# A change to a kernel

A Trainium2 kernel in Tile for eight cores. Each change is traced through the code before it is run; then its result is given, and at the end why.

## The inputs

From the reference program:

~~~python
D_MODEL = 1024
BATCH = 1
SEQ = 256
DEPTH = 1
MIX_WIDTH = D_MODEL
HEAD_DIM = 64
RWKV_WIDTH = MIX_WIDTH // 2
RWKV_HEADS = RWKV_WIDTH // HEAD_DIM
MOBA_WIDTH = MIX_WIDTH - RWKV_WIDTH
MOBA_HEADS = MOBA_WIDTH // HEAD_DIM
DECAY_LORA = 64
ICLR_LORA = 64
GATE_LORA = 128
DECAY_SCALE = math.exp(-0.5)
GN_EPS = 64e-5
MOBA_BLOCK = 256
MOBA_TOPK = 3
MOBA_Q_CHUNK = 32
MEM_LEN = 256
XATTN_HEADS = 4
XATTN_HEAD_DIM = D_MODEL // XATTN_HEADS
D_FF = 4 * D_MODEL
NORM_EPS = 1e-6
RWKV_IN = 3 * RWKV_WIDTH + DECAY_LORA + ICLR_LORA + GATE_LORA
MOBA_IN = 3 * MOBA_WIDTH
IN_WIDTH = RWKV_IN + MOBA_IN
kernel_name = "hymba_rwkv7_moba_xattn_sqrelu"
_drawn_inputs = setup_float32
def setup_float32(seed: int = 0) -> dict:
    key = jax.random.key(0)
    ks = jax.random.split(key, 26)
    L = DEPTH
    f32 = jnp.float32
    nrm = lambda k, shape, s: jax.random.normal(k, shape, f32) * s
    return {
        "x": nrm(ks[0], (BATCH, SEQ, D_MODEL), 1.0),
        "mem": nrm(ks[1], (BATCH, MEM_LEN, D_MODEL), 1.0),
        "norm_mix": 1.0 + nrm(ks[2], (L, D_MODEL), 0.02),
        "w_in": nrm(ks[3], (L, D_MODEL, IN_WIDTH), D_MODEL ** -0.5),
        "rwkv_mu": jax.random.uniform(ks[4], (L, RWKV_IN), f32),
        "rwkv_w0": jax.random.uniform(ks[5], (L, RWKV_WIDTH), f32, -3.0, 1.0),
        "rwkv_w_up": nrm(ks[6], (L, DECAY_LORA, RWKV_WIDTH), 0.1 * DECAY_LORA ** -0.5),
        "rwkv_a0": nrm(ks[7], (L, RWKV_WIDTH), 0.1),
        "rwkv_a_up": nrm(ks[8], (L, ICLR_LORA, RWKV_WIDTH), 0.1 * ICLR_LORA ** -0.5),
        "rwkv_g_up": nrm(ks[9], (L, GATE_LORA, RWKV_WIDTH), GATE_LORA ** -0.5),
        "rwkv_k_k": 0.85 + nrm(ks[10], (L, RWKV_WIDTH), 0.02),
        "rwkv_k_a": 1.0 + nrm(ks[11], (L, RWKV_WIDTH), 0.02),
        "rwkv_r_k": nrm(ks[12], (L, RWKV_HEADS, HEAD_DIM), 0.1),
        "rwkv_ln_w": 1.0 + nrm(ks[13], (L, RWKV_WIDTH), 0.02),
        "rwkv_ln_b": nrm(ks[14], (L, RWKV_WIDTH), 0.01),
        "w_mix_out": nrm(ks[15], (L, MIX_WIDTH, D_MODEL), MIX_WIDTH ** -0.5),
        "norm_xattn": 1.0 + nrm(ks[16], (L, D_MODEL), 0.02),
        "norm_mem": 1.0 + nrm(ks[17], (L, D_MODEL), 0.02),
        "w_xq": nrm(ks[18], (L, D_MODEL, D_MODEL), D_MODEL ** -0.5),
        "w_xkv": nrm(ks[19], (L, D_MODEL, 2 * D_MODEL), D_MODEL ** -0.5),
        "w_xo": nrm(ks[20], (L, D_MODEL, D_MODEL), D_MODEL ** -0.5),
        "norm_ffn": 1.0 + nrm(ks[21], (L, D_MODEL), 0.02),
        "w_ff1": nrm(ks[22], (L, D_MODEL, D_FF), D_MODEL ** -0.5),
        "w_ff2": nrm(ks[23], (L, D_FF, D_MODEL), D_FF ** -0.5),
        "norm_final": 1.0 + nrm(ks[24], (D_MODEL,), 0.02),
    }
def setup_float32(seed=0):
    import zlib
    import numpy as np
    out = dict(_drawn_inputs(seed))
    spreads = {}
    factors = {'norm_mix': 3.729,
     'rwkv_w_up': 8.0,
     'rwkv_a0': 3.055,
     'rwkv_a_up': 3.557,
     'rwkv_k_k': 200.0,
     'rwkv_k_a': 6.699,
     'rwkv_ln_w': 49.143,
     'rwkv_ln_b': 172.425,
     'norm_xattn': 8.0,
     'norm_mem': 8.0,
     'norm_ffn': 16.98,
     'norm_final': 23.547}
    for name, (base, spread) in spreads.items():
        noise = np.random.default_rng([zlib.crc32(name.encode()), seed]).standard_normal(out[name].shape)
        drawn = base * np.exp(spread * noise) if base else spread * noise
        out[name] = __import__('jax').numpy.asarray(drawn.astype(out[name].dtype))
    for name, factor in factors.items():
        out[name] = (out[name] * factor).astype(out[name].dtype)
    return out
def setup_inputs():
    return {k: jnp.asarray(v).astype(jnp.bfloat16) for k, v in setup_float32(0).items()}
~~~

## The kernel

This version passes the check below. Parts that the changes do not touch are left out, as marked.

~~~python
import contextlib
import math
import numpy as np
import ml_dtypes
from concourse import mybir, bass
from concourse.libnrt import PhysicalAddress, get_dma_mask_from_physical, logical_to_physical_core_id
from concourse.kernels.custom_comms.operand import DstId, remote_transfer
BF = mybir.dt.bfloat16
F32 = mybir.dt.float32
ACT = mybir.ActivationFunctionType
ALU = mybir.AluOpType
AX = mybir.AxisListType
GROUPS = [list(range(8))]
EPS = 1e-6
GN_EPS = 64e-5
SDEC = 0.5 * math.exp(-0.5)
def input_shard_spec():
    a = ("core_a", "core_b", "hbm")
    return {
        "rwkv_w0": (None, a),
        "rwkv_w_up": (None, None, a),
        "rwkv_a0": (None, a),
# ... lines 23 to 34 left out
def _consts():
# ... lines 36 to 39 left out
    def blk(n):
        return (i[:, None] // n == i[None, :] // n).astype(np.float32)
    def lev(l):
        return up * (blk(2 ** l) - blk(2 ** (l - 1)))
# ... lines 44 to 52 left out
    bf = ml_dtypes.bfloat16
    return eye.astype(bf), eye, late.astype(bf), f
def kernel(tc, ins, outs):
    nc = tc.nc
# ... lines 57 to 62 left out
    with tc.sbuf_pool(name="sb", bufs=1) as sb, tc.psum_pool(name="psp", bufs=4) as pp, \
            tc.psum_pool(name="psq", bufs=2) as pq_, tc.psum_pool(name="psm", bufs=2) as pm_:
        def S(shape, dt, name):
            return sb.tile(shape, dt, name=name)
        def PS(name, dt=F32):
            return pp.tile([128, 512 if dt == F32 else 1024], dt, name=name, tag="ps")
        def PX(name, dt=F32):
            return pq_.tile([128, 512 if dt == F32 else 1024], dt, name=name, tag="px")
        def PM(name, dt=F32):
            return pm_.tile([128, 512 if dt == F32 else 1024], dt, name=name, tag="pm")
        mm = nc.tensor.matmul
        TT = nc.vector.tensor_tensor
        TS = nc.vector.tensor_scalar
        STT = nc.vector.scalar_tensor_tensor
# ... lines 77 to 87 left out
        wh = {}
        def load_head(nm, base):
            wh[nm] = S([128, 8, 64], BF, "w_" + nm)
            nc.sync.dma_start(
                out=wh[nm][:],
                in_=w_in[0, :, bass.ds(pid * 64 + base, 64)].rearrange("(k p) n -> p k n", p=128))
        nc.sync.dma_start(out=xt[:, 0, :], in_=ins["x"][0, 0:128, :])
# ... lines 95 to 161 left out
        def load_kv(i, w):
            return nc.sync.dma_start(
                out=w[:],
                in_=ins["w_xkv"][0, :, bass.ds(hd * 256 + 1024 * i, 256)].rearrange("(k p) n -> p k n", p=128))
        def load_xo(d):
            return nc.sync.dma_start(
                out=wxo[:, d],
                in_=ins["w_xo"][0, 128 * d:128 * d + 128, :].rearrange("p (j b c) -> p j (b c)", j=4, b=2)[
                    :, :, bass.ds((pid % 2) * 128, 128)])
# ... lines 171 to 186 left out
        def load_gain(n):
            g = S([128, 256], BF, "g_" + n)
            src = ins[n][0] if n != "norm_final" else ins[n]
            for j in range(4):
                nc.sync.dma_start(
                    out=g[32 * j:32 * j + 32, :], in_=src[256 * j:256 * j + 256].unsqueeze(0).broadcast_to([32, 256]))
            gains[n] = g
# ... lines 194 to 196 left out
        def after(d, inst):
            tc.add_manual_dep(
                d.ins, inst.ins.name,
                mybir.DependencyInfo(mybir.DependencyClass.Sync, mybir.DependencyReason.DATA), reason="dma order")
        def col(t, i):
            return t[:, i:i + 1]
        ET = mybir.EngineType
        sched = tc.manual_schedule(engines={ET.PE, ET.DVE, ET.Activation, ET.Pool})
        sched.__enter__()
        def heat(n, after=None, width=256):
            with tc.issue_after(after.ins) if after is not None else contextlib.nullcontext():
                pw = PX("pwarm")
                for _ in range(n):
                    mm(pw[:, 0:width], lhsT=warm[:, 0:128], rhs=warm[:, 0:width], start=True, stop=True)
        def powm(x, name, n):
            r = S([128, n], F32, name)
            nc.gpsimd.tensor_tensor(out=r[:], in0=x, in1=nhalf[:, 0:n], op=ALU.pow)
            return r
        heat(16)
        psn = PS("psn", BF)
        nc.tensor.transpose(psn[:, 0:8], nmix[:], ident[0:8, 0:8])
# ... lines 218 to 225 left out
        def x_rs(b):
            TS(out=msx[:, b:b + 1], in0=ssx[:, b:b + 1], scalar1=1.0 / 1024, scalar2=EPS, op0=ALU.mult, op1=ALU.add)
            nc.gpsimd.tensor_tensor(out=rsx[:, b:b + 1], in0=msx[:, b:b + 1], in1=nhalf[:, 0:1], op=ALU.pow)
        pts = []
        for k in range(8):
            pt = (PS if k < 4 else PX if k < 6 else PM)(f"x_pt{k}", BF)
            pts.append(pt)
            for b in range(2):
                nc.tensor.transpose(pt[:, 128 * b:128 * b + 128], xt[:, b, 128 * k:128 * k + 128], ident[:])
            if k < 6:
                TS(out=uT[:, k, 1:257], in0=pt[:, 0:256], scalar1=col(gT, k), scalar2=None, op0=ALU.mult)
            else:
                act(out=uT[:, k, 1:257], in_=pt[:, 0:256], func=ACT.Copy, scale=col(gT, k))
            if k == 0:
# ... lines 240 to 244 left out
        nc.gpsimd.tensor_copy(out=aupbd[64:128, 64:128], in_=aupbd[0:64, 0:64])
        heat(6)
        def zcp(w, name, PS=PS):
            ps = PS("z_" + name)
            for k in range(8):
                for c in range(2):
                    mm(ps[64 * c:64 * c + 64, 0:129], lhsT=w[:, k, :], rhs=uT[:, k, 128 * c:128 * c + 129],
                       start=(k == 0), stop=(k == 7))
            return ps
        def mix_a(ps, n, rst, name):
            zs = S([128, n + 1], F32, "zs_" + name)
            TT(out=zs[:], in0=ps[:, 0:n + 1], in1=rst[:, 0:n + 1], op=ALU.mult)
            return zs
        def mix_b(zs, i, n, dt, name):
            t = S([128, n], F32, "mt_" + name)
            m = S([128, n], dt, "m_" + name)
            act(out=t[:], in_=zs[:, 1:n + 1], func=ACT.Copy, scale=col(OM, i))
            return t, m
        def mix_c(zs, tm, i, n):
            t, m = tm
            STT(out=m[:], in0=zs[:, 0:n], scalar=col(P, i), in1=t[:], op0=ALU.mult, op1=ALU.add)
            return m
        pz_k = zcp(wh["k"], "k")
        prs = PX("prs")
        for b in range(2):
            mm(prs[:, 128 * b:128 * b + 128], lhsT=rsx[:, b:b + 1].broadcast_to([128, 128]), rhs=identf[:],
               start=True, stop=True)
        psp_ = PX("pspar", BF)
        nc.tensor.transpose(psp_[:, 0:9], prow[:], ident[0:9, 0:9])
        P = S([128, 13], F32, "P")
        OM = S([128, 13], F32, "OM")
        HP = S([128, 13], F32, "HP")
        C0 = S([128, 1], F32, "C0")
        nc.vector.tensor_copy(out=rscp[64:128, 0:129], in_=prs[64:128, 127:256])
        nc.scalar.copy(out=rscp[0:64, 1:129], in_=prs[0:64, 0:128])
        nc.vector.tensor_copy(out=P[:, 0:9], in_=psp_[:, 0:9])
        nc.gpsimd.tensor_scalar(out=OM[:, 0:5], in0=P[:, 0:5], scalar1=-1.0, scalar2=1.0, op0=ALU.mult, op1=ALU.add)
        nc.gpsimd.tensor_scalar(out=HP[:, 5:9], in0=P[:, 5:9], scalar1=0.5, scalar2=None, op0=ALU.mult)
        nc.gpsimd.tensor_scalar(out=C0[:], in0=HP[:, 8:9], scalar1=-1.0, scalar2=1.0, op0=ALU.mult, op1=ALU.add)
        nc.scalar.copy(out=rsf[:, 1:257], in_=prs[:, 0:256])
        pz_wd = zcp(wl[:, :, 0:64], "wd")
        pz_ad = zcp(wl[:, :, 64:128], "ad")
# ... lines 287 to 295 left out
        mtad = mix_b(zs_ad, 4, 128, BF, "ad")
        pz_r = zcp(wh["r"], "r", PM)
        nc.gpsimd.tensor_copy(out=prow2[0:3, 64:128], in_=prow2[0:3, 0:64])
        psp2 = PS("pspar2", BF)
        nc.tensor.transpose(psp2[:, 0:4], prow2[:], ident[0:4, 0:4])
        nc.vector.tensor_copy(out=P[:, 9:13], in_=psp2[:, 0:4])
        nc.gpsimd.tensor_scalar(
            out=OM[:, 12:13], in0=P[:, 12:13], scalar1=-1.0, scalar2=1.0, op0=ALU.mult, op1=ALU.add)
        pgd = PX("psgd")
        def gd_mm(ks):
            for k in ks:
                mm(pgd[:, 0:257], lhsT=wl[:, k, 128:256], rhs=uT[:, k, :], start=(k == 0), stop=(k == 7))
        gd_mm(range(0, 3))
        G = {}
        def spread2_a(src, name, a, b, op0, op1, fill=None):
            p2 = PS(name + "_p2")
            mm(p2[:, 0:2], lhsT=src, rhs=obd[:, 0:128:64], start=True, stop=True)
            if fill is not None:
                fill()
            x = S([128, 2], F32, name + "_x")
            TS(out=x[:], in0=p2[:, 0:2], scalar1=a, scalar2=b, op0=op0, op1=op1)
            return powm(x[:], name + "_r", 2)
        def spread2_b(r, name):
            pb = PS(name + "_pb")
            for c in range(2):
                G["last"] = mm(pb[64 * c:64 * c + 64, 0:128], lhsT=r[:, c:c + 1].broadcast_to([128, 64]),
                               rhs=identf[:], start=True, stop=True)
            return pb
        rkk = spread2_a(sq[:], "kk", 1e-24, 1.0, ALU.max, ALU.mult, lambda: gd_mm(range(3, 6)))
        twd = S([128, 128], BF, "twd")
        act(out=twd[:], in_=mwd[:], func=ACT.Tanh)
        mad = mix_c(zs_ad, mtad, 4, 128)
        psw = PS("psw")
        mm(psw[:, 0:128], lhsT=wupbd[:], rhs=twd[:], start=True, stop=True)
        psa = PS("psa")
        mm(psa[:, 0:128], lhsT=aupbd[:], rhs=mad[:], start=True, stop=True)
        gd_mm(range(6, 8))
        th = S([128, 128], F32, "th")
        act(out=th[:], in_=psw[:, 0:128], func=ACT.Tanh, scale=0.5, bias=col(HP, 5))
        zs_r = mix_a(pz_r, 128, rscp, "r")
        ta = S([128, 128], F32, "ta")
        act(out=ta[:], in_=psa[:, 0:128], func=ACT.Tanh, scale=0.5, bias=col(HP, 6))
        inv = spread2_b(rkk, "kk")
        pz_v = zcp(wh["v"], "v", PM)
        nc.vector.tensor_tensor_scan(
            out=cs[:, 1:129], data0=ones[:], data1=th[:], initial=0.0, op0=ALU.add, op1=ALU.add)
        EW = S([128, 129], F32, "EW")
        EWi = S([128, 128], F32, "EWi")
        act(out=EW[:], in_=cs[:], func=ACT.Exp, scale=-SDEC)
        act(out=EWi[:], in_=cs[:, 1:129], func=ACT.Exp, scale=SDEC)
        mtr = mix_b(zs_r, 0, 128, F32, "r")
        kkn = S([128, 128], F32, "kkn")
        STT(out=kkn[:], in0=mk[:], scalar=col(P, 7), in1=inv[:, 0:128], op0=ALU.mult, op1=ALU.mult)
        b2 = S([128, 128], F32, "b2")
        STT(out=b2[:], in0=ta[:], scalar=1.0, in1=kkn[:], op0=ALU.add, op1=ALU.mult)
        ar = S([128, 2, 128], BF, "ar")
        STT(out=ar[:, 0, :], in0=kkn[:], scalar=-1.0, in1=EW[:, 0:128], op0=ALU.mult, op1=ALU.mult)
        be = S([128, 128], BF, "be")
        TT(out=be[:], in0=b2[:], in1=EWi[:], op=ALU.mult)
        zs_v = mix_a(pz_v, 128, rscp, "v")
        mtv = mix_b(zs_v, 2, 128, F32, "v")
        gdr = S([128, 257], F32, "gdr")
        nc.scalar.copy(out=gdr[:], in_=pgd[:, 0:257])
        ka = S([128, 128], F32, "ka")
        nc.gpsimd.tensor_scalar(out=ka[:], in0=ta[:], scalar1=col(HP, 8), scalar2=C0[:], op0=ALU.mult, op1=ALU.add)
        kp = S([128, 128], F32, "kp")
        nc.gpsimd.tensor_tensor(out=kp[:], in0=mk[:], in1=ka[:], op=ALU.mult)
        kap = S([128, 128], BF, "kap")
        nc.gpsimd.tensor_tensor(out=kap[:], in0=kp[:], in1=EWi[:], op=ALU.mult)
        zs_gd = S([128, 257], F32, "zs_gd")
        nc.gpsimd.tensor_tensor(out=zs_gd[:], in0=gdr[:], in1=rsf[:], op=ALU.mult)
        Z1, M, RB, RA = [None] * 2, [None] * 2, [None] * 2, [None] * 2
        pas, AKRK = [], []
        for c in range(2):
            s = slice(64 * c, 64 * c + 64)
            pa = PS(f"pa{c}")
            mm(pa[:, 128:256], lhsT=be[s, :], rhs=ar[s, 0, :], start=True, stop=True)
            i_pa = mm(pa[:, 0:128], lhsT=ar[s, 0, :], rhs=be[s, :], start=True, stop=True)
            pas.append(pa)
        pka = []
        for c in range(2):
            s = slice(64 * c, 64 * c + 64)
            pk = PX(f"pka{c}")
            pka.append(pk)
            mm(pk[:, 0:128], lhsT=kap[s, :], rhs=ar[s, 0, :], start=True, stop=True)
            AKRK.append(S([128, 2, 128], BF, f"akrk_{c}"))
            RA[c] = S([128, 64 * (c + 1)], BF, f"rai_{c}")
        pmn = PM("pmn", BF)
        nc.tensor.transpose(pmn[:, 0:24], grow[:], ident[0:24, 0:24])
        gall = S([128, 24], F32, "gall")
        pqk = PM("pqk")
        def qk_mm(ks):
            for k in ks:
                mm(pqk[:, 0:256], lhsT=wmqk[:, k, :, :], rhs=uT[:, k, 1:257], start=(k == 0), stop=(k == 7))
        qk_mm(range(0, 3))
        for c in range(2):
            z = S([128, 128], BF, f"z1_{c}")
            TT(out=z[:], in0=pas[c][:, 128:256], in1=m_z1, op=ALU.mult)
            Z1[c] = z
            m = S([128, 128], BF, f"mi_{c}")
            TT(out=m[:], in0=pas[c][:, 0:128], in1=m_lo, op=ALU.mult)
            M[c] = m
        mv = mix_c(zs_v, mtv, 2, 128)
        nc.scalar.copy(out=gall[:], in_=pmn[:, 0:24])
        mtgd, mgd = mix_b(zs_gd, 12, 256, F32, "gd")
        mug = S([128, 256], F32, "mug")
        nc.gpsimd.tensor_scalar(out=mug[:], in0=zs_gd[:, 0:256], scalar1=col(P, 12), scalar2=None, op0=ALU.mult)
        nc.gpsimd.tensor_tensor(out=mgd[:], in0=mug[:], in1=mtgd[:], op=ALU.add)
        bks = S([128, 2, 128], BF, "bks")
        nc.gpsimd.tensor_scalar(
            out=bks[:, 1, :], in0=kap[:], scalar1=EW[:, 128:129], scalar2=None, op0=ALU.mult)
        nc.gpsimd.tensor_scalar(
            out=bks[:, 0, :], in0=be[:], scalar1=EW[:, 128:129], scalar2=0.5, op0=ALU.mult, op1=ALU.mult)
        glw = S([128, 128], F32, "glw")
        bg = S([128, 128], F32, "bg")
        bv = S([128, 128], F32, "bv")
        bon = S([128, 128], BF, "bon")
        sg = S([128, 256], BF, "sg")
# ... lines 414 to 418 left out
        def gate1():
            act(out=tg[:], in_=mgd[:], func=ACT.Tanh, scale=0.5)
        def gate0():
            nc.gpsimd.tensor_scalar(out=kp[:], in0=kp[:], scalar1=col(P, 9), scalar2=None, op0=ALU.mult)
            nc.gpsimd.tensor_tensor(out=bon[:], in0=mr[:], in1=kp[:], op=ALU.mult)
        def gate1p():
            nc.gpsimd.tensor_scalar(out=sg[:], in0=tg[:], scalar1=0.5, scalar2=0.5, op0=ALU.mult, op1=ALU.add)
        def gate2():
            pg = PS("psg")
            for c in range(2):
                mm(pg[64 * c:64 * c + 64, 0:128], lhsT=gup[:], rhs=sg[:, 128 * c:128 * c + 128],
                   start=True, stop=True)
            mm(pg[:, 128:256], lhsT=obd, rhs=bon[:], start=True, stop=True)
            G["pg"] = pg
        gb = S([128, 256], F32, "gb")
        def gate3():
            act(out=glw[:], in_=G["pg"][:, 0:128], func=ACT.Copy, scale=col(P, 10))
        def gate4():
            nc.scalar.copy(out=gb[:], in_=G["pg"][:, 0:256])
        def gate5():
            nc.gpsimd.tensor_tensor(out=bv[:], in0=gb[:, 128:256], in1=mv[:], op=ALU.mult)
            nc.gpsimd.tensor_scalar(out=bv[:], in0=bv[:], scalar1=col(P, 11), scalar2=None, op0=ALU.add)
            nc.gpsimd.tensor_tensor(out=bg[:], in0=bv[:], in1=gb[:, 0:128], op=ALU.mult)
        rs8 = S([128, 2], F32, "rs8")
        nc.gpsimd.tensor_scalar(out=rs8[:], in0=rsx[:], scalar1=0.125, scalar2=None, op0=ALU.mult)
        def moba_q():
            nc.scalar.copy(out=mq[:], in_=pqk[0:64, 0:256])
        def moba_k():
            TT(out=mkk[:], in0=pqk[64:128, 0:256], in1=rsf[64:128, 1:257], op=ALU.mult)
        def moba_v():
            pmv = PS("pmv")
            for b in range(2):
                for k in range(8):
                    mm(pmv[:, 64 * b:64 * b + 64], lhsT=uT[:, k, 1 + 128 * b:129 + 128 * b], rhs=wmv[:, k, :],
                       start=(k == 0), stop=(k == 7))
            G["pmv"] = pmv
        def moba_ve():
            for b in range(2):
                act(out=mvt[:, b, :], in_=G["pmv"][:, 64 * b:64 * b + 64], func=ACT.Copy, scale=col(rsx, b))
        A = [dict(), dict()]
# ... lines 459 to 461 left out
        def att1():
            pss = PS("pss")
            for b in (1, 0):
                w = 128 * (b + 1)
                A[b]["ps"] = pss[:, 0:256] if b else pss[:, 256:384]
                mm(A[b]["ps"], lhsT=mq[:, 128 * b:128 * b + 128], rhs=mkk[:, 0:w], start=True, stop=True)
        def att2(b):
            w = 128 * (b + 1)
            A[b]["sc"] = sc = S([128, w], F32, f"sc{b}")
            TT(out=sc[:], in0=A[b]["ps"], in1=caus2[:, 256 - w:256], op=ALU.add)
        def att2m(b):
            mx = S([128, 1], F32, f"mx{b}")
            nc.vector.tensor_reduce(out=mx[:], in_=A[b]["sc"][:], axis=AX.X, op=ALU.max, negate=True)
            A[b]["mx"] = mx8 = S([128, 1], F32, f"mx8{b}")
            TT(out=mx8[:], in0=mx[:], in1=rs8[:, b:b + 1], op=ALU.mult)
        def att3(b):
            w = 128 * (b + 1)
            A[b]["pe"] = pe = S([128, w], BF, f"pe{b}")
            A[b]["sm"] = sm = S([128, 1], F32, f"sm{b}")
            act(out=pe[:], in_=A[b]["sc"][:], func=ACT.Exp, bias=A[b]["mx"][:], scale=rs8[:, b:b + 1], accum_out=sm[:])
        def att3n(b):
            w = 128 * (b + 1)
            ri = S([128, 1], F32, f"ri{b}")
            nc.vector.reciprocal(out=ri[:], in_=A[b]["sm"][:])
            A[b]["pn"] = pn = S([128, w], BF, f"pn{b}")
            TS(out=pn[:], in0=A[b]["pe"][:], scalar1=ri[:], scalar2=None, op0=ALU.mult)
        def att4t(b):
            w = 128 * (b + 1)
            ppt = PX(f"ppt{b}", BF)
            for i in range(b + 1):
                nc.tensor.transpose(ppt[:, 128 * i:128 * i + 128], A[b]["pn"][:, 128 * i:128 * i + 128], ident[:])
            A[b]["ppt"] = ppt
        def att4e(b):
            w = 128 * (b + 1)
            ppt = A[b]["ppt"]
            A[b]["pT"] = pT = S([128, w], BF, f"pT{b}")
            nc.scalar.copy(out=pT[:], in_=ppt[:, 0:w])
        def att5(b):
            po = PS(f"po{b}")
            for i in range(b + 1):
                mm(po[64:128, 0:128], lhsT=mvt[:, i, :], rhs=A[b]["pT"][:, 128 * i:128 * i + 128],
                   start=(i == 0), stop=(i == b))
            nc.scalar.copy(out=ysend[64:128, 128 * b:128 * b + 128], in_=po[64:128, 0:128])
        gM = gall[:, 0:8]
        gT2 = {n: gall[:, 8 + 8 * i:16 + 8 * i].rearrange("p (j h) -> p h j", h=2)
               for i, n in enumerate(("norm_xattn", "norm_ffn"))}
        mT = S([128, 8, 256], BF, "mT")
        rsmf = S([128, 256], F32, "rsmf")
        VO = S([128, 2, 512], BF, "VO")
        KV = {"K": S([128, 2, 256], BF, "KT"), "V": S([128, 2, 256], BF, "VT")}
# ... lines 512 to 515 left out
        def mem_sq(b):
            for h in range(2):
                s = slice(512 * h, 512 * h + 512)
                nc.gpsimd.tensor_tensor(out=msq[:, s], in0=memt[:, b, s], in1=memt[:, b, s], op=ALU.mult)
        def mem_add():
            w = 512
            while w >= 128:
                o = ms128[:] if w == 128 else msq[:, 0:w]
                nc.gpsimd.tensor_tensor(out=o, in0=msq[:, 0:w], in1=msq[:, w:2 * w], op=ALU.add)
                w //= 2
        def mem_r0():
            junk = S([128, 1024], BF, "mjunk")
            act(out=junk[:], in_=memt[:, 0, :], func=ACT.Square, accum_out=ssm[:, 0:1])
        def mem_r():
            nc.vector.tensor_reduce(out=ssm[:, 1:2], in_=ms128[:], axis=AX.X, op=ALU.add)
            ms = S([128, 2], F32, "msm")
            TS(out=ms[:], in0=ssm[:], scalar1=1.0 / 1024, scalar2=EPS, op0=ALU.mult, op1=ALU.add)
            nc.gpsimd.tensor_tensor(out=rsm[:], in0=ms[:], in1=nhalf[:], op=ALU.pow)
        mpt = {}
        def mem_tp(k):
            mpt[k] = pt = PM(f"m_pt{k}", BF)
            for b in range(2):
                nc.tensor.transpose(pt[:, 128 * b:128 * b + 128], memt[:, b, 128 * k:128 * k + 128], ident[:])
        def mem_te(k):
            pt = mpt[k]
            if k % 2:
                act(out=mT[:, k, :], in_=pt[:, 0:256], func=ACT.Copy, scale=col(gM, k))
            else:
                TS(out=mT[:, k, :], in0=pt[:, 0:256], scalar1=col(gM, k), scalar2=None, op0=ALU.mult)
        def mem_rs():
            pms = PS("pms")
            for b in range(2):
                mm(pms[:, 128 * b:128 * b + 128], lhsT=rsm[:, b:b + 1].broadcast_to([128, 128]), rhs=identf[:],
                   start=True, stop=True)
            nc.scalar.copy(out=rsmf[:], in_=pms[:, 0:256])
        kvp = {}
        def kv_mm(nm, d):
            w = wxk if nm == "K" else wxv
            kvp[nm, d] = pk_ = (PX if nm == "K" else PM)(f"p{nm}{d}")
            for k in range(8):
                mm(pk_[:, 0:256], lhsT=w[:, k, 128 * d:128 * d + 128], rhs=mT[:, k, :], start=(k == 0), stop=(k == 7))
        def kv_ev(nm, d):
            if nm == "V":
                (nc.scalar.copy if d else nc.vector.tensor_copy)(out=KV[nm][:, d, :], in_=kvp[nm, d][:, 0:256])
                return
            TT(out=KV[nm][:, d, :], in0=kvp[nm, d][:, 0:256], in1=rsmf[:], op=ALU.mult)
        def vo_p(mb):
            pv_ = PM(f"pVO{mb}")
            for d in range(2):
                mm(pv_[:], lhsT=KV["V"][:, d, 128 * mb:128 * mb + 128], rhs=wxo[:, d].rearrange("p j c -> p (j c)"),
                   start=(d == 0), stop=(d == 1))
            act(out=VO[:, mb, :], in_=pv_[:], func=ACT.Copy, scale=col(rsm, mb))
        IZs, RAs = {}, {0: RA}
        def lower(l):
            nonlocal M
            nM = [None] * 2
            IZs[l + 1] = [None] * 2
            for c in range(2):
                pA = PS(f"pA{c}_{l}")
                mm(pA[:, 0:128], lhsT=ident[:], rhs=ident[:], start=True, stop=False)
                if l == 1:
                    mm(pA[:, 0:128], lhsT=M[c][:], rhs=ident[:], start=False, stop=False)
                    mm(pA[:, 0:128], lhsT=M[c][:], rhs=Z1[c][:], start=False, stop=True)
                else:
                    mm(pA[:, 0:128], lhsT=M[c][:], rhs=IZs[l][c][:], start=False, stop=True)
                IZs[l + 1][c] = S([128, 128], BF, f"iz{c}_{l + 1}")
                TT(out=IZs[l + 1][c][:], in0=pA[:, 0:128], in1=late[:, 4 + l + 1, :], op=ALU.mult)
                if l < 6:
                    pB = PS(f"pB{c}_{l}")
                    if l == 1:
                        mm(pB[:, 0:128], lhsT=ident[:], rhs=M[c][:], start=True, stop=False)
                        mm(pB[:, 0:128], lhsT=Z1[c][:], rhs=M[c][:], start=False, stop=True)
                    else:
                        mm(pB[:, 0:128], lhsT=IZs[l][c][:], rhs=M[c][:], start=True, stop=True)
                    nM[c] = S([128, 128], BF, f"m{c}_{l}")
                    nc.scalar.copy(out=nM[c][:], in_=pB[:, 0:128])
            M = nM
        def right(l):
            RAs[l] = [None] * 2
            for c in range(2):
                w = 64 * (c + 1)
                src = RAs[l - 1][c]
                pC = PX(f"pC{c}_{l}")
                if l == 1:
                    mm(pC[:, 0:w], lhsT=ident[:], rhs=src[:], start=True, stop=False)
                    G["c"] = mm(pC[:, 0:w], lhsT=Z1[c][:], rhs=src[:], start=False, stop=True)
                else:
                    G["c"] = mm(pC[:, 0:w], lhsT=IZs[l][c][:], rhs=src[:], start=True, stop=True)
                RAs[l][c] = S([128, w], BF, f"ra{c}_{l}")
                if c == 0:
                    nc.vector.tensor_copy(out=RAs[l][c][:], in_=pC[:, 0:w])
                else:
                    G["ra"] = nc.scalar.copy(out=RAs[l][c][:], in_=pC[:, 0:w])
        lower(1)
        psv = PM("psv")
        mm(psv[:, 0:128], lhsT=mv[:], rhs=cbd, start=True, stop=True)
        mm(psv[:, 128:256], lhsT=ar[:, 0, :], rhs=ident[:], start=True, stop=True)
        Vt = S([128, 2, 64], BF, "Vt")
        nc.scalar.copy(out=Vt[:], in_=psv[:, 0:128].rearrange("p (a b) -> p a b", b=64))
        nc.scalar.copy(out=RA[1][:, 64:128], in_=psv[:, 192:256])
        for c in range(2):
            TT(out=AKRK[c][:, 0, :], in0=pka[c][:, 0:128], in1=m_k[:, 0, :], op=ALU.mult)
        lower(2)
        qk_mm(range(3, 6))
        p0 = PX("pr")
        for c in range(2):
            mm(p0[:, 64 * c:64 * c + 64], lhsT=AKRK[c][:, 0, :], rhs=Vt[:, c, :], start=True, stop=True)
        for c in range(2):
            nc.scalar.copy(out=RA[c][:, 0:64], in_=p0[:, 64 * c:64 * c + 64])
        mr = mix_c(zs_r, mtr, 0, 128)
        lower(3)
# ... lines 627 to 636 left out
        right(3)
        pkr = [PM(f"pkr{c}") for c in range(2)]
        for c in range(2):
            s = slice(64 * c, 64 * c + 64)
# ... lines 641 to 649 left out
        bkt = S([128, 2, 64], BF, "bkt")
        nc.scalar.copy(out=bkt[:], in_=pbk[:, 0:256].rearrange("p (a b) -> p a b", b=128)[:, :, 0:64])
        att1()
        att2(1)
        right(5)
        gate2()
        att2(0)
        att2m(1)
        mem_add()
        right(6)
        gate3()
        for c in range(2):
            rb = S([128, 128], BF, f"rb_{c}")
            TT(out=rb[:], in0=pkr[c][:, 128:256], in1=m_rb, op=ALU.mult)
            RB[c] = rb
        right(7)
        gate4()
        gate5()
        att3(1)
        for c in range(2):
            TT(out=AKRK[c][:, 1, :], in0=pkr[c][:, 0:128], in1=m_k[:, 1, :], op=ALU.mult)
        RA = RAs[7]
        pst = PS("pst")
        mm(pst[64:128, 0:64], lhsT=bkt[:, 1, :], rhs=Vt[:, 0, :], start=True, stop=False)
        mm(pst[64:128, 0:64], lhsT=bkt[:, 0, :], rhs=RA[0][:], start=False, stop=True)
        ph = PS("ph")
        mm(ph[64:128, 0:128], lhsT=RA[1][:, 64:128], rhs=RB[1][:], start=True, stop=True)
        py = PX("py")
        mm(py[0:64, 0:128], lhsT=Vt[:, 0, :], rhs=AKRK[0][:, 1, :], start=True, stop=False)
        mm(py[0:64, 0:128], lhsT=RA[0][:], rhs=RB[0][:], start=False, stop=True)
        mm(py[64:128, 0:128], lhsT=Vt[:, 1, :], rhs=AKRK[1][:, 1, :], start=True, stop=False)
        mm(py[64:128, 0:128], lhsT=RA[1][:, 0:64], rhs=RB[1][:], start=False, stop=False)
        ST = S([128, 64], BF, "ST")
        nc.vector.tensor_copy(out=ST[64:128, :], in_=pst[64:128, 0:64])
        HT = S([128, 128], BF, "HT")
        TT(out=HT[64:128, :], in0=ph[64:128, 0:128], in1=ar[64:128, 1, :], op=ALU.add)
        moba_v()
        mm(py[64:128, 0:128], lhsT=ST[64:128, :], rhs=HT[64:128, :], start=False, stop=True)
        att2m(0)
        ysq = S([128, 128], BF, "ysq")
        act(out=ysq[:], in_=py[:, 0:128], func=ACT.Square)
        att3(0)
        att3n(1)
        rgn = spread2_a(ysq[:], "gn", 1.0 / 64, GN_EPS, ALU.mult, ALU.add)
        att4t(1)
        heat(4)
        yg = S([128, 128], F32, "yg")
        TT(out=yg[:], in0=py[:, 0:128], in1=glw[:], op=ALU.mult)
        moba_ve()
        att4e(1)
        att3n(0)
        att4t(0)
        att5(1)
        heat(3)
        yrs = spread2_b(rgn, "gn")
        att4e(0)
        yn = S([128, 128], F32, "yn")
        TT(out=yn[:], in0=yg[:], in1=yrs[:, 0:128], op=ALU.mult)
        att5(0)
        for c in range(2):
            s = slice(64 * c, 64 * c + 64)
            i_ys = TT(out=ysend[0:64, 128 * c:128 * c + 128], in0=yn[s, :], in1=bg[s, :], op=ALU.add)
        mem_r0()
        for k in range(2):
            mem_tp(k)
        heat(6)
        for k in range(2):
            mem_te(k)
        yall = S([128, 8, 32], BF, "yall")
        with tc.collective(replica_groups=GROUPS, shared_outs=[yall[:]], sems=1) as cc:
            inc = cc.remote_dma_broadcast_einops(
                yall[:], ysend[:].rearrange("p (s f) -> p s f", f=32),
                remote_sem=cc.sems[0], rearrange="R p S f -> S p R f")
            cc.wait_inc(cc.sems[0], inc, acquire=[yall[:]])
        after(nc.sync.dma_start(
            out=wf1[:, 0:4], in_=ins["w_ff1"][0].rearrange("(k p) n -> p k n", p=128)[:, 0:4]), i_ys)
        def project(lhs, w, name):
            ps = PS("pj_" + name)
            for k in range(8):
                for j in range(4):
                    G["pj"] = mm(ps[32 * j:32 * j + 32, 0:256], lhsT=lhs(k), rhs=w[:, k, 256 * j:256 * j + 256],
                                 start=(k == 0), stop=(k == 7))
            return ps
        def mean_sq(h, name, out=None):
            junk = S([128, 256], BF, name + "_j")
            part = S([128, 1], F32, name + "_part")
            act(out=junk[:], in_=h[:], func=ACT.Square, accum_out=part[:])
            pt = PS(name + "_pt")
            mm(pt[:, 0:1], lhsT=gmat, rhs=part[:], start=True, stop=True)
            ms = None
            if out is None:
                ms = S([128, 1], F32, name + "_ms")
                out = ms[:]
            TS(out=out, in0=pt[:, 0:1], scalar1=1.0 / 1024, scalar2=EPS, op0=ALU.mult, op1=ALU.add)
            return ms
        def turned(src, name):
            pt = PS(name + "_ptr", BF)
            for hh in range(2):
                G["last"] = nc.tensor.transpose(
                    pt[:, 128 * hh:128 * hh + 128], src[:, 128 * hh:128 * hh + 128], ident[:])
            return pt
        def gained(o, src, n, hh):
            TT(out=o[:, hh].rearrange("p (j t) -> p j t", t=32), in0=src.rearrange("p (j t) -> p j t", t=32),
               in1=gT2[n][:, hh, :].unsqueeze(2).broadcast_to([128, 4, 32]), op=ALU.mult)
        flag = S([128, 2], BF, "flag")
        i_y = nc.gpsimd.tensor_copy(out=flag[:, 0:1], in_=yall[:, 0, 0:1])
        pm = project(lambda k: yall[:, k, :], wmix, "mix")
        for k in range(2, 5):
            mem_tp(k)
        h1b = S([128, 256], BF, "h1b")
        TT(out=h1b[:], in0=pm[:, 0:256], in1=xres[:], op=ALU.add)
        mem_te(3)
        h1 = S([128, 256], F32, "h1")
        TT(out=h1[:], in0=pm[:, 0:256], in1=xres[:], op=ALU.add)
        hpay = S([128, 2, 128], BF, "hpay")
        pht = PS("h_ptr", BF)
        for hh in range(2):
            nc.tensor.transpose(pht[:, 128 * hh:128 * hh + 128], h1b[:, 128 * hh:128 * hh + 128], ident[:])
        for hh in range(2):
            gained(hpay, pht[:, 128 * hh:128 * hh + 128], "norm_xattn", hh)
        ms1 = mean_sq(h1, "n1")
        mem_te(2)
        mem_te(4)
        for k in range(5, 8):
            mem_tp(k)
            mem_te(k)
        halls = [S([128, 8, 128], BF, f"hall{hh}") for hh in range(2)]
        mall = S([128, 8, 1], F32, "mall")
        with tc.collective(replica_groups=GROUPS, shared_outs=[halls[0][:], halls[1][:], mall[:]], sems=3) as cc:
            for hh in range(2):
                inc = cc.remote_dma_broadcast_einops(
                    halls[hh][:], hpay[:, hh], remote_sem=cc.sems[1 + hh], repeat="R p f -> S p R f")
            inc0 = cc.remote_dma_broadcast_einops(
                mall[:], ms1[:], remote_sem=cc.sems[0], repeat="R p f -> S p R f")
            for hh in range(2):
                cc.wait_inc(cc.sems[1 + hh], inc, acquire=[halls[hh][:]])
            cc.wait_inc(cc.sems[0], inc0, acquire=[mall[:]])
        mem_r()
        kv_mm("K", 0)
        kv_mm("K", 1)
        mem_rs()
        kv_mm("V", 0)
        kv_ev("K", 0)
        kv_ev("K", 1)
        kv_mm("V", 1)
        kv_ev("V", 0)
        kv_ev("V", 1)
        finall = [S([128, 1024], BF, f"finall{i}") for i in range(2)]
        msel = S([128, 2, 8], F32, "msel")
        i_h = nc.gpsimd.tensor_tensor(
            out=msel[:], in0=mall[:].rearrange("p r o -> p o r").broadcast_to([128, 2, 8]),
            in1=sel, op=ALU.mult)
        w1 = ins["w_ff1"][0].rearrange("(k p) n -> p k n", p=128)
        after(nc.sync.dma_start(out=wf1[:, 4:8], in_=w1[:, 4:8]), i_h)
        after(nc.sync.dma_start(out=wf2[:], in_=ins["w_ff2"][0].rearrange("(k p) n -> p k n", p=128)), i_h)
        mst = S([128, 2], F32, "mst")
        nc.vector.tensor_reduce(out=mst[:], in_=msel[:], axis=AX.X, op=ALU.add)
        rst = powm(mst[:], "rst", 2)
        r16 = S([128, 2], F32, "r16")
        nc.gpsimd.tensor_scalar(out=r16[:], in0=rst[:], scalar1=1.0 / 16, scalar2=None, op0=ALU.mult)
        hv = [halls[hh][:].rearrange("p r (j t) -> p r j t", j=4) for hh in range(2)]
        qT = S([128, 2, 256], BF, "qT")
        pqs = [PS(f"pq{d}") for d in range(2)]
        for hh in range(2):
            for d in range(2):
                for k in range(hh, 8, 2):
                    mm(pqs[d][:, 0:256], lhsT=wxq[:, k, 128 * d:128 * d + 128], rhs=hv[hh][:, :, k // 2, :],
                       start=(k == 0), stop=(k == 7))
        for d in range(2):
            (nc.vector.tensor_copy if d else nc.scalar.copy)(out=qT[:, d, :], in_=pqs[d][:, 0:256])
        eT = S([128, 2, 2, 128], BF, "eT")
        psxs, ens = [], []
# ... lines 822 to 839 left out
        vo_p(1)
        heat(4)
        for tt in range(2):
            xri = S([128, 1], F32, f"xri{tt}")
# ... lines 844 to 846 left out
            pe_ = turned(en, f"eT{tt}")
            nc.scalar.copy(out=eT[:, :, tt, :], in_=pe_[:, 0:256].rearrange("p (m t) -> p m t", m=2))
        xpart = S([128, 8, 4, 32], BF, "xpart")
        for q in range(2):
            pxo = PS(f"pxo{q}")
            for jj in range(2):
                for mb in range(2):
                    mm(pxo[:, 256 * jj:256 * jj + 256], lhsT=VO[:, mb, 128 * (2 * q + jj):128 * (2 * q + jj) + 128],
                       rhs=eT[:, mb].rearrange("p a t -> p (a t)"), start=(jj == 0 and mb == 0),
                       stop=(jj == 1 and mb == 1))
            (nc.scalar.copy if q else nc.vector.tensor_copy)(
                out=xpart[:, :, 2 * q:2 * q + 2, :].rearrange("p s j t -> p j s t"),
                in_=pxo[:].rearrange("p (j s t) -> p j s t", j=2, s=8))
        for i in range(2):
            nc.vector.memset(finall[i][:], 0.0)
        heat(10)
        xrecv = S([128, 8, 128], BF, "xrecv")
        with tc.collective(replica_groups=GROUPS, shared_outs=[xrecv[:]], sems=1) as cc:
            inc = cc.remote_dma_broadcast_einops(
                xrecv[:], xpart[:].rearrange("p s j t -> p s (j t)"), remote_sem=cc.sems[0], rearrange="R p S f -> S p R f")
            cc.wait_inc(cc.sems[0], inc, acquire=[xrecv[:]])
        pft = PX("pft")
        for hh in range(2):
            mm(pft[:, 128 * hh:128 * hh + 128], lhsT=h1b[:, 128 * hh:128 * hh + 128], rhs=ident[:],
# ... lines 871 to 874 left out
        for hh in range(2):
            gained(fT, pft[:, 128 * hh:128 * hh + 128], "norm_ffn", hh)
        pxs = PX("pxs")
        for hh in range(2):
            for h in range(4):
                mm(pxs[:, 128 * hh:128 * hh + 128], lhsT=xrecv[:, 2 * h + hh, :], rhs=ident[:],
                   start=(h == 0), stop=(h == 3))
        h2 = S([128, 256], F32, "h2")
        TT(out=h2[:], in0=pxs[:, 0:256], in1=h1[:], op=ALU.add)
        ms2 = mean_sq(h2, "n2")
        heat(14)
        rq2 = S([128, 1], F32, "rq2")
        nc.vector.reciprocal(out=rq2[:], in_=ms2[:])
# ... lines 888 to 896 left out
        pgs = [PS(f"pg{s2}") for s2 in range(4)]
        pfs = [PX("pfa"), PX("pfb")]
        def ff1(i, hh):
            pf = pfs[i // 2]
            o = 256 * (i % 2)
            for k in range(hh, 8, 2):
                mm(pf[:, o:o + 256], lhsT=wf1[:, k, 128 * i:128 * i + 128], rhs=fv[hh][:, :, k // 2, :],
                   start=(i % 2 == 0 and k == 0), stop=(i % 2 == 1 and k == 7))
        def relu2(i):
            pf = pfs[i // 2]
            o = 256 * (i % 2)
            rl = S([128, 256], F32, f"rl{i}")
            act(out=rl[:], in_=pf[:, o:o + 256], func=ACT.Relu)
            TT(out=aT[:, i].rearrange("p r t -> p (r t)"), in0=rl[:], in1=rl[:], op=ALU.mult)
        def ff2(i, ch):
            for j in range(4):
                cb = 2 * j + ch
                mm(pgs[2 * ch + j // 2][:, 256 * (j % 2):256 * (j % 2) + 256], lhsT=wf2[:, i, 128 * cb:128 * cb + 128],
                   rhs=aT[:, i].rearrange("p r t -> p (r t)"),
                   start=(i == 0 and j % 2 == 0), stop=(i == 3 and j % 2 == 1))
        fparts = [S([128, 8, 4, 32], BF, f"fpart{ch}") for ch in range(2)]
        frecvs = [S([128, 8, 128], BF, f"frecv{ch}") for ch in range(2)]
        def ff_out(ch):
            for q in range(2):
                (nc.scalar.copy if q else nc.vector.tensor_copy)(
                    out=fparts[ch][:, :, 2 * q:2 * q + 2, :].rearrange("p s j t -> p j s t"),
                    in_=pgs[2 * ch + q][:].rearrange("p (j s t) -> p j s t", j=2, s=8))
# ... lines 924 to 940 left out
        ff_out(1)
        heat(6)
        with tc.collective(replica_groups=GROUPS, shared_outs=[f[:] for f in frecvs], sems=2) as cc:
            for ch in range(2):
# ... lines 945 to 953 left out
        for ch in range(2):
            s = slice(128 * ch, 128 * ch + 128)
            STT(out=h3[:, s], in0=prs_[ch][:, 0:128], scalar=rq2[:], in1=h2[:, s], op0=ALU.mult, op1=ALU.add)
        ms3 = mean_sq(h3, "n3")
        h3g = S([128, 256], F32, "h3g")
# ... lines 959 to 987 left out
        for hf in range(2):
            eng = nc.scalar if hf else nc.sync
            eng.dma_start(out=outs[0][0, 128 * hf:128 * hf + 128, :], in_=finall[hf][:])
~~~

## The check

Each version is built for the chip and then run in the instruction-level simulator with its race detector on. The run must end, and the outputs must be finite and agree with the reference within bounds. A version can fail by a data race, a semaphore race, a deadlock, NaN or inf, wrong values, a read of memory that it has not written, or a refusal by the build. The simulator fills memory that was never written with NaN and refuses most reads of bytes that still belong to an earlier tile. Tile gives a tile its slot at its first write; tiles of one tag take their slots in the order in which the code first writes them, while other ready work may be reordered; a deadlock over slots is found when the kernel is built.

## Change 1, to the kernel above

~~~diff
--- before.py
+++ after.py
@@ -352,10 +352,10 @@
         STT(out=ar[:, 0, :], in0=kkn[:], scalar=-1.0, in1=EW[:, 0:128], op0=ALU.mult, op1=ALU.mult)
         be = S([128, 128], BF, "be")
         TT(out=be[:], in0=b2[:], in1=EWi[:], op=ALU.mult)
+        gdr = S([128, 257], F32, "gdr")
+        nc.scalar.copy(out=gdr[:], in_=pgd[:, 0:257])
         zs_v = mix_a(pz_v, 128, rscp, "v")
         mtv = mix_b(zs_v, 2, 128, F32, "v")
-        gdr = S([128, 257], F32, "gdr")
-        nc.scalar.copy(out=gdr[:], in_=pgd[:, 0:257])
         ka = S([128, 128], F32, "ka")
         nc.gpsimd.tensor_scalar(out=ka[:], in0=ta[:], scalar1=col(HP, 8), scalar2=C0[:], op0=ALU.mult, op1=ALU.add)
         kp = S([128, 128], F32, "kp")
@@ -366,6 +366,7 @@
         nc.gpsimd.tensor_tensor(out=zs_gd[:], in0=gdr[:], in1=rsf[:], op=ALU.mult)
         Z1, M, RB, RA = [None] * 2, [None] * 2, [None] * 2, [None] * 2
         pas, AKRK = [], []
+        heat(2)
         for c in range(2):
             s = slice(64 * c, 64 * c + 64)
             pa = PS(f"pa{c}")
@@ -549,8 +550,14 @@
                    start=True, stop=True)
             nc.scalar.copy(out=rsmf[:], in_=pms[:, 0:256])
         kvp = {}
-        def kv_mm(nm, d):
+        def kv_mm(nm, d, part=None):
             w = wxk if nm == "K" else wxv
+            if part != 1:
+                kvp[nm, d] = (PX if nm == "K" else PM)(f"p{nm}{d}")
+            pk_ = kvp[nm, d]
+            for k in range(8) if part is None else range(4 * part, 4 * part + 4):
+                mm(pk_[:, 0:256], lhsT=w[:, k, 128 * d:128 * d + 128], rhs=mT[:, k, :], start=(k == 0), stop=(k == 7))
+            return
             kvp[nm, d] = pk_ = (PX if nm == "K" else PM)(f"p{nm}{d}")
             for k in range(8):
                 mm(pk_[:, 0:256], lhsT=w[:, k, 128 * d:128 * d + 128], rhs=mT[:, k, :], start=(k == 0), stop=(k == 7))
@@ -683,25 +690,31 @@
         nc.vector.tensor_copy(out=ST[64:128, :], in_=pst[64:128, 0:64])
         HT = S([128, 128], BF, "HT")
         TT(out=HT[64:128, :], in0=ph[64:128, 0:128], in1=ar[64:128, 1, :], op=ALU.add)
-        moba_v()
+        mem_tp(0)
+        mem_tp(1)
         mm(py[64:128, 0:128], lhsT=ST[64:128, :], rhs=HT[64:128, :], start=False, stop=True)
         att2m(0)
+        mem_te(0)
         ysq = S([128, 128], BF, "ysq")
         act(out=ysq[:], in_=py[:, 0:128], func=ACT.Square)
-        att3(0)
-        att3n(1)
-        rgn = spread2_a(ysq[:], "gn", 1.0 / 64, GN_EPS, ALU.mult, ALU.add)
-        att4t(1)
-        heat(4)
+        moba_v()
         yg = S([128, 128], F32, "yg")
         TT(out=yg[:], in0=py[:, 0:128], in1=glw[:], op=ALU.mult)
+        rgn = spread2_a(ysq[:], "gn", 1.0 / 64, GN_EPS, ALU.mult, ALU.add)
+        mem_te(1)
+        att3n(1)
+        att3(0)
+        mem_tp(2)
+        att4t(1)
+        heat(2)
+        mem_te(2)
+        att4e(1)
         moba_ve()
-        att4e(1)
+        yrs = spread2_b(rgn, "gn")
         att3n(0)
         att4t(0)
         att5(1)
-        heat(3)
-        yrs = spread2_b(rgn, "gn")
+        mem_tp(3)
         att4e(0)
         yn = S([128, 128], F32, "yn")
         TT(out=yn[:], in0=yg[:], in1=yrs[:, 0:128], op=ALU.mult)
@@ -709,12 +722,13 @@
         for c in range(2):
             s = slice(64 * c, 64 * c + 64)
             i_ys = TT(out=ysend[0:64, 128 * c:128 * c + 128], in0=yn[s, :], in1=bg[s, :], op=ALU.add)
+        mem_te(3)
+        for k in range(4, 8):
+            mem_tp(k)
+            mem_te(k)
         mem_r0()
-        for k in range(2):
-            mem_tp(k)
-        heat(6)
-        for k in range(2):
-            mem_te(k)
+        kv_mm("K", 0, 0)
+        heat(3)
         yall = S([128, 8, 32], BF, "yall")
         with tc.collective(replica_groups=GROUPS, shared_outs=[yall[:]], sems=1) as cc:
             inc = cc.remote_dma_broadcast_einops(
@@ -754,11 +768,9 @@
         flag = S([128, 2], BF, "flag")
         i_y = nc.gpsimd.tensor_copy(out=flag[:, 0:1], in_=yall[:, 0, 0:1])
         pm = project(lambda k: yall[:, k, :], wmix, "mix")
-        for k in range(2, 5):
-            mem_tp(k)
+        kv_mm("K", 0, 1)
         h1b = S([128, 256], BF, "h1b")
         TT(out=h1b[:], in0=pm[:, 0:256], in1=xres[:], op=ALU.add)
-        mem_te(3)
         h1 = S([128, 256], F32, "h1")
         TT(out=h1[:], in0=pm[:, 0:256], in1=xres[:], op=ALU.add)
         hpay = S([128, 2, 128], BF, "hpay")
@@ -768,11 +780,7 @@
         for hh in range(2):
             gained(hpay, pht[:, 128 * hh:128 * hh + 128], "norm_xattn", hh)
         ms1 = mean_sq(h1, "n1")
-        mem_te(2)
-        mem_te(4)
-        for k in range(5, 8):
-            mem_tp(k)
-            mem_te(k)
+        kv_mm("K", 1)
         halls = [S([128, 8, 128], BF, f"hall{hh}") for hh in range(2)]
         mall = S([128, 8, 1], F32, "mall")
         with tc.collective(replica_groups=GROUPS, shared_outs=[halls[0][:], halls[1][:], mall[:]], sems=3) as cc:
@@ -785,10 +793,8 @@
                 cc.wait_inc(cc.sems[1 + hh], inc, acquire=[halls[hh][:]])
             cc.wait_inc(cc.sems[0], inc0, acquire=[mall[:]])
         mem_r()
-        kv_mm("K", 0)
-        kv_mm("K", 1)
+        kv_mm("V", 0)
         mem_rs()
-        kv_mm("V", 0)
         kv_ev("K", 0)
         kv_ev("K", 1)
         kv_mm("V", 1)
~~~

### Trace

1. The diff, hunk by hunk.
- H1: the `gdr` copy out of `pgd` (tag "px") moves ahead of `mix_a(pz_v, ...)`; ScalarE order only.
- H2: new `heat(2)` before `pa{c}`: one more "px" tile `pwarm`, two matmuls.
- H3: `kv_mm` gains `part`: part 0 makes the tile and runs k=0..3, part 1 runs k=4..7 on the same tile; the old body is dead after `return`.
- H4: `mem_tp(0..3)` and `mem_te(0..2)` (tag "pm") move into the tail of the mixer; `moba_v`, `yg`, `yrs`, the attention steps and the heats are reordered (tags "ps", "px").
- H5: `mem_te(3)`, k=4..7, `mem_r0()`, `kv_mm("K", 0, 0)`, `heat(3)` before the first collective.
- H6: `kv_mm("K", 0, 1)` after `project`.
- H7: `kv_mm("K", 1)` before the second collective.
- H8: `kv_mm("V", 0)` before `mem_rs()`.

2. Pool sizes: "ps" has `bufs=4`, "px" and "pm" have `bufs=2`. A tile gets its slot at its first write, in code order within the tag, and frees it after its last access. `tc.manual_schedule(engines={ET.PE, ET.DVE, ET.Activation, ET.Pool})` covers these four engines; whether it pins each to code order is not printed, so both readings are kept. Under the strict one a slot may safely come from a tile whose last access precedes the new write in code.

3. H1. `nc.scalar.copy(out=gdr[:], in_=pgd[:, 0:257])` needs `gd_mm(range(6, 8))`, which is written earlier. On ScalarE it sits between `mtr` and `mtv`; it depends on neither. The reader `zs_gd` still follows it.

4. H2. Does `pwarm` find a "px" slot? `prs` was last read by `nc.scalar.copy(out=rsf[:, 1:257], ...)`, `pspar` by the copy into `P`, and `pgd` by the copy just traced. Both slots can be free. `pwarm` has no reader and frees after its second matmul, so `pka0` and `pka1` get the two slots. Lines 287 to 295 are left out and may hold further tiles.

5. H4, tag "pm". `pkr0` and `pkr1` are last read by `TT(out=AKRK[c][:, 1, :], in0=pkr[c][:, 0:128], ...)`, before `mem_tp(0)`. By hand: `m_pt0`, `m_pt1` take both slots; `mem_te(0)` frees one, `mem_te(1)` the other; `m_pt2` is written after both; `mem_te(2)`; `m_pt3`; `mem_te(3)`; then k=4, 5, 6, 7 alternate write and read. At most two are live. `gM` comes from `gall`, copied long before. The load of `memt` is in lines left out.

6. H4, the open group in `py`. The two transposes now lie between `mm(py[64:128, ...], start=False, stop=False)` and the closing matmul. The Trainium skill, "PSUM — Partial Sum Buffer", says a 2-byte transpose clears the written-bits of the bank it writes. `m_pt0` and `m_pt1` are "pm" tiles and `py` is "px", live together, hence different banks: the bits of `py` survive.

7. H4, tag "px": `py`, `ppt1`, `pwarm`, `ppt0`. `py` is last read by `TT(out=yg[:], in0=py[:, 0:128], ...)`, now ahead of `att4t(1)`. `ppt1` takes one slot, `heat(2)` the one `py` left, `att4e(1)` frees `ppt1`, `ppt0` follows, `att4e(0)` frees it. Names: `att3n(1)` needs `att3(1)` (earlier), `att3(0)` needs `att2m(0)` (earlier), `att5(1)` needs `mvt` from `moba_ve()` and `pT` from `att4e(1)`, both earlier.

8. H4, tag "ps": `pst`, `ph`, `pmv`, `gn_p2`, `gn_pb`, `po1`, `po0`. `pst` and `ph` are read by the `ST` and `HT` lines; `pmv` frees at `moba_ve()`, `gn_p2` at its `TS`. At `po1` only `gn_pb` is live; it frees at `yn`. Four slots suffice.

9. H5 and H6, tag "px". `pK0` is written with `start=(k == 0)` for k=0..3, reading `mT[:, k, :]`, all eight filled by then. `heat(3)` takes the second slot; its `start=True` clears another bank. Part 1 reads `kvp["K", 0]`, accumulates k=4..7 with start false, stop at k=7. `pj_mix` is a "ps" tile. By the same page a `first_mm`, or a 2-byte transpose as in step 6, in the bank of `pK0` would clear the open group's bits, and none hits it. The load of `wxk` (`load_kv`) is called in lines left out; if that call precedes this point in code, Tile orders the read after it. That line is unseen.

10. H7. `pK1` takes the slot of the `heat(3)` tile. Now both "px" slots are held until `kv_ev("K", 0)` and `kv_ev("K", 1)`. Is any "px" tile first written in between? Printed lines: `h_ptr` and `n1_pt` are `PS`, `pV0` is `PM`, `pms` is `PS`; no `heat` falls between `kv_mm("K", 1)` and the evacuations. So nothing waits on these slots.

11. H8. `kv_ev("K", d)` reads `rsmf`, written in `mem_rs()` from `rsm`, written in `mem_r()` from `ssm[:, 0:1]` (`mem_r0()`, earlier) and `ms128` (`mem_add()`, earlier). `pV0` and `pV1` take the two "pm" slots, free since `mem_te(6)` and `mem_te(7)`. Order on TensorE: `pV0` group, `pms`, `pV1` group; `pms` waits for GpSimd's `rsm`, which does not depend on TensorE work after it.

12. A "px" tile stays live across both collectives. Does a cycle pass through them? The first sends `ysend`, finished by `i_ys` and `att5(0)`, neither behind `pK0`. `project` waits for `yall`; part 1 follows it on TensorE. The second sends `hpay` and `ms1`, made before `kv_mm("K", 1)`. No printed wait closes a cycle. How the builder treats a PSUM tile live across `tc.collective` is not shown, and the Trainium skill does not say.

13. Removed blocks. `heat(4)`, `heat(3)`, `heat(6)` carried no data dependence. The `after(...)` edges on `i_ys` and `i_h` are untouched. No new operand form appears: every moved instruction keeps its engine, slices and dtype. `mem_te` on ScalarE and VectorE read different tiles, in different banks while they are live together; the two readers of `py`, `ysq` on ScalarE and `yg` on VectorE, are now closer together, and Tile serializes same-bank accesses of two engines within a tile.

14. Weighing. No slot count exceeds its pool, each moved read has its writer earlier in the printed code, and no accumulation group loses its bits. The riskiest new access is the split group on `pK0`, closed by `if part != 1:`, which reuses the tile, and by `start=(k == 0)`, with the `heat(3)` tile in the other slot. The remaining risks rest on unseen lines: the place of the `wxk` load and tiles in the omitted ranges. The forecast is that this version passes.

Verdict before the run: it passes the check (chance of passing: 80 in 100).

### Result

The version passed the check.

## Why change 1 passed

A near version deadlocked:

~~~text
concourse.bass_interp.DeadlockException: Deadlock detected!
Tile pwarm_477 (needed by I-478, InstMatmult from kernel.py::210) is waiting for a slot of tag 'px' of pool 'psq' (bufs=2); all of that tag's slots are held by pka0_469, pka1_473.
If the tiles on a line above must be live at the same time, raise bufs= for their tag or give some of them another tag.
Core 0, ins I-479, InstMatmult from kernel.py::210 deadlocked waiting for instruction I-478, InstMatmult from kernel.py::210 to start in instruction I-479
Core 0, ins I-481, InstMatmult from kernel.py::385 deadlocked waiting for instruction I-479, InstMatmult from kernel.py::210 to start in instruction I-481
[cut]
~~~

From that version to this one:

~~~diff
--- before.py
+++ after.py
@@ -367,4 +367,5 @@
         Z1, M, RB, RA = [None] * 2, [None] * 2, [None] * 2, [None] * 2
         pas, AKRK = [], []
+        heat(2)
         for c in range(2):
             s = slice(64 * c, 64 * c + 64)
@@ -381,5 +382,4 @@
             AKRK.append(S([128, 2, 128], BF, f"akrk_{c}"))
             RA[c] = S([128, 64 * (c + 1)], BF, f"rai_{c}")
-        heat(2)
         pmn = PM("pmn", BF)
         nc.tensor.transpose(pmn[:, 0:24], grow[:], ident[0:24, 0:24])
~~~

The tightest place is tag "px", with `bufs=2`. Every `heat` takes a "px" tile, `pw = PX("pwarm")`. The deciding rule comes from the checker's stated slot rule and the message: a tile gets its slot at its first write, in code order within the tag, and holds it until its last access.

In the near version `heat(2)` stood after the loop that writes `pka0` and `pka1`. The message shows the effect: `pwarm_477` waits for a "px" slot, and both are held by `pka0_469` and `pka1_473`. Their reader, `TT(out=AKRK[c][:, 0, :], in0=pka[c][:, 0:128], ...)`, comes after `lower(1)` in code. On VectorE it follows the `Z1`, `M` and `IZs` lines, and the `IZs` lines need TensorE work written after the heat. The message shows I-479 waiting on I-478 and I-481 on I-479. The closing edge is cut from the message and likely runs through VectorE order.

In the passing version `heat(2)` precedes `pa = PS(f"pa{c}")`. `prs`, `pspar` and `psgd` have had their last reads there, and `pwarm` has no reader, so it frees before `pka0` and `pka1` need both slots. Later, `yg` reads `py` before `att4t(1)` and the second `heat(2)`, and no `PX` tile is written between `kv_mm("K", 1)` and `kv_ev("K", 0)`. A chip run of this version: not run.

The trace in hindsight. Step 4 decided it: it placed the new `heat(2)` ahead of `pka0` and `pka1`, the placement the near version broke. Steps 7 and 10 closed the other full points of "px". Step 6 miscounts: `mem_tp(0)` and `mem_tp(1)` issue two transposes each, so four lie inside the open group on `py`, not two; its conclusion about the banks stands. Step 14 overstates in saying that each moved read has its writer earlier in the printed code: the loads of `memt` and `wxk` are not printed at their place, as steps 5 and 9 note. 

Steps 4, 5 and 9 rested on left-out lines: further tiles, the load of `memt`, the load of `wxk`. The pass settles these for the check, and also step 12's doubt about `pK0` staying live across `tc.collective`. On step 2's open question, the near message shows TensorE matmuls waiting for the one before to start, which favours the strict reading for that engine.

To carry over. When a warm-up call that allocates from a two-slot PSUM tag is inserted or moved, list the tiles of that tag live at that line. If both slots are held by tiles whose last reads depend on TensorE work written after the call, and TensorE is pinned to code order as under `tc.manual_schedule` here, the slot wait closes a cycle.
